# One transformer layer: recurrent mixer, convolution, grouped attention and routed experts

A Trainium2 kernel in Tile, and a series of changes to it. Each change is traced through the code, then its result is given.

The kernel normalises and modulates 256 context and 512 latent tokens, runs a recurrent mixer, a convolution branch and four groups of attention heads, and then routes tokens to sixteen experts. In the attention part a `Filler` interleaves projection work with 64 attention units: `fill` spends credits, a convolution is two columns of eight yields of 2, so 32 credits (for a split one, 16 in `early_part` and 16 in `later_part`), and `total` prices a query item like a convolution. `queries(g)` and `turn_queries(g)` each queue four transposing entries in `aside`; a `turn_keys` entry goes through a `tp` buffer into `kst`, which has two buffers. Inside `tc.manual_schedule(engines=MANUAL)` PE and SP keep the order of the code, while ACT, DVE and GpSimd may be reordered. PSUM has eight banks (the Trainium skill, PSUM — Partial Sum Buffer); beside the two of `d` they hold two buffers of `psc`, each an `sc` of two banks and a `tp` of one.

## The inputs

The reference program's inputs, by name, type and shape:

~~~text
x: float32 [1, 512, 1024]
c: float32 [1, 1024]
ctx: float32 [1, 256, 1024]
c_ctx: float32 [1024]
ada_w: float32 [1, 1024, 6144]
ada_b: float32 [1, 6144]
norm1_g: float32 [1, 1024]
norm2_g: float32 [1, 1024]
w_in: float32 [1, 1024, 12800]
hg_lb_logits: float32 [1, 2, 1024]
hg_norm_g: float32 [1, 1024]
conv_w: float32 [1, 3, 1024]
q_norm_g: float32 [1, 64]
k_norm_g: float32 [1, 64]
w_proj_a: float32 [1, 1024, 1024]
w_proj_b: float32 [1, 1024, 1024]
w_proj_c: float32 [1, 1024, 1024]
w_out: float32 [1, 1024, 1024]
router_w: float32 [1, 1024, 16]
w_gate: float32 [1, 16, 1024, 1024]
w_up: float32 [1, 16, 1024, 1024]
w_down: float32 [1, 16, 1024, 1024]
final_norm_g: float32 [1024]
~~~

## The kernel

This version passes the check below. Parts that the changes do not touch are left out, as marked.

~~~python
from contextlib import ExitStack
import numpy as np
import concourse.bass as bass
import concourse.tile as tile
from concourse import mybir
F32 = mybir.dt.float32
F32R = mybir.dt.float32r
U8 = mybir.dt.uint8
AF = mybir.ActivationFunctionType
OP = mybir.AluOpType
AX = mybir.AxisListType
PSUM = bass.MemoryType.PSUM
D = 1024
S = 512
CT = 256
NT = CT + S
KC = D // 128
HEADS = 8
EPS = 1e-6
W_Q, W_ZF, W_ZB, W_I, W_G, W_P5, W_P6, W_P7 = (i * 1024 for i in range(8))
W_AQ = 8192
W_AK = 9216
W_AV = 9472
W_GATE = 9728
NE = 16
CAP = 64
RING = 20
LASTC = ((0, 256), (256, 256), (512, 256), (768, 128), (896, 128))
WARM = (0, 0, 2, 2, 2, 1, 1, 1)
WEND = 2
LATE = 2
ORDER = ("r6 r7 r8 r9 r10 r11 r12 r13 r19 a0 r0 r1 r2 r4 r18 r3 r5 r14 r15 r16 r17 b2 b0 b1").split()
MANUAL = {mybir.EngineType.SP, mybir.EngineType.PE}
NRAW = 2
AFTER = 2
LAG = 3
STEP = (7.0, 4.3)
AHEAD = 300
PTS = 6
def body(tc, x, ctx, cvec, ada_w, ada_b, ada_b0, n1g, n2g, hgn, convw, qg, kg, fng, w_in, w_pa, w_pb, w_pc, w_out,
# ... lines 41 to 43 left out
    def opn(name, side="left", space=None, bufs=1, **kw):
        e = ExitStack()
        if space is None:
            p = e.enter_context(tc.tile_pool(name=name, bufs=bufs, side=side, **kw))
        else:
            p = e.enter_context(tc.tile_pool(name=name, bufs=bufs, space=space, **kw))
        es.push(lambda *a, e=e: e.close())
        return p, e
    const, const_e = opn("const")
    ident = const.tile([128, 128], F32, name="ident")
    identr = const.tile([128, 128], F32R, name="identr")
    eps = const.tile([128, 1], F32, name="eps")
    idle = const.tile([128, 1], F32, name="idle")
    ones = const.tile([128, 128], F32, name="ones")
    gfc = const.tile([128, KC], F32, name="gfc")
    sc0 = const.tile([128, KC], F32, name="sc0")
    iota = const.tile([128, 68], F32, name="iota")
    vecs = const.tile([128, 8, 8], F32, name="vecs")
    ab = const.tile([128, 2, 2, 8], F32, name="ab")
    ab2 = const.tile([128, 2, 8], F32, name="ab2")
    adab = const.tile([128, 2, 8], F32, name="adab")
    sel = const.tile([128, NE], F32, name="sel")
    rt = const.tile([128, KC, NE], F32, name="rt")
    sso = const.tile([128, HEADS, 4], F32, name="sso")
    ps, ps_e = opn("ps", space=PSUM, bufs=2)
    def preload(sums):
        act.activation(idle, sums, AF.Sqrt)
    def split(hi, lo, src):
        act.activation(hi, src, AF.Copy)
        dve.tensor_sub(lo, src, hi)
    sp.dma_start(ident, ident_d)
    act.dma_start(vecs[:, 0], n1g)
# ... lines 76 to 87 left out
    oK = oTp.tile([128, 4, D], F32, name="oK")
    hlp, hl_e = opn("hlp")
    hH = hlp.tile([128, KC, S], F32R, name="hH")
    hL = hlp.tile([128, KC, S], F32R, name="hL")
    hcp, hc_e = opn("hcp")
    cH = hcp.tile([128, KC, CT], F32R, name="cH")
    cL = hcp.tile([128, KC, CT], F32R, name="cL")
    st, st_e = opn("st", side="right")
    cs = st.tile([128, KC, 2], F32, name="cs")
    sp.dma_start(cs, cvec)
    sc = st.tile([128, KC, 32], F32, name="sc")
    dve.memset(sc, 0.0)
    sg0 = st.tile([128, KC, 2], F32, name="sg0")
# ... lines 101 to 103 left out
    xin = st.tile([128, 6, D], F32, name="xin")
# ... lines 105 to 107 left out
    def wraw():
        return ws.tile([128, 2048], F32, name="raw", bufs=NRAW)
    ss = st.tile([128, 6], F32, name="ss")
    xnT = st.tile([128, KC, NT], F32, name="xnT")
    for t in range(6):
        junk = st.tile([128, D], F32, name="junk")
# ... lines 114 to 121 left out
    def adaw():
        turn[0] ^= 1
        return st.tile([128, 2048], F32, name="adaw", bufs=2) if turn[0] else wraw()
    def modulation(c):
# ... lines 126 to 129 left out
        p = ps.tile([128, 512], F32, name="d")
# ... lines 131 to 134 left out
        m = st.tile([128, 256], F32, name="mod", bufs=2)
        dve.tensor_copy(m, p[:, :256])
        q = p[:, 256:260]
        for s2 in range(2):
            pe.matmul(q[:, 2 * s2:2 * s2 + 2], m[:, s2 * 128:s2 * 128 + 128], sel[:, 0:2], start=True, stop=True)
        dve.tensor_scalar(ab[:, :, 0, c], q[:, 2:4], adab[:, 1, c:c + 1], vecs[:, 0, c:c + 1], op0=OP.add, op1=OP.mult)
        dve.tensor_scalar(ab[:, :, 1, c], q[:, 0:2], adab[:, 0, c:c + 1], None, op0=OP.add)
    last_w = []
    def every2(v, k):
        o = k // 2 * 256 + k % 2
        return v[:, o:o + 255:2]
    def wblock(src, c0, n=256):
        raw = ws.tile([128, KC, n], F32, name="raw", bufs=NRAW)
        load = sp.dma_start(raw, src[:, c0:c0 + n].rearrange("(k p) n -> p k n", p=128))
        last_w.append(load)
        wh = ws.tile([128, KC, n], F32R, name="wh")
        wl = ws.tile([128, KC, n], F32R, name="wl")
        split(wh, wl, raw)
        return wh, wl
    def mm3_steps(p, lh, ll, rh, rl):
        for k in range(KC):
            pe.matmul(p, lh(k), rh(k), start=k == 0, stop=False)
            pe.matmul(p, lh(k), rl(k), start=False, stop=False)
            pe.matmul(p, ll(k), rh(k), start=False, stop=k == KC - 1)
            yield
    def mm3(*a):
        for _ in mm3_steps(*a):
            pass
    def cols(w, i):
        return (lambda k: w[0][:, k, i * 128:(i + 1) * 128]), (lambda k: w[1][:, k, i * 128:(i + 1) * 128])
    def lat_T(w, i, act_h=None, act_l=None):
        p = ps.tile([128, 512], F32, name="d")
        a, b = act_h if act_h is not None else hH, act_l if act_l is not None else hL
        mm3(p, *cols(w, i), lambda k: a[:, k], lambda k: b[:, k])
        return p
    def lat_T_steps(w, i):
        p = ps.tile([128, 512], F32, name="d")
        for _ in mm3_steps(p, *cols(w, i), lambda k: hH[:, k], lambda k: hL[:, k]):
            yield 2
        return p
    def ctx_T_steps(w, i):
        p = ps.tile([128, 512], F32, name="d")
        for _ in mm3_steps(p[:, :CT], *cols(w, i), lambda k: cH[:, k], lambda k: cL[:, k]):
            yield 1
        return p
    def tok(w, t, p):
        for _ in tok_steps(w, t, p):
            pass
    def tok_steps(w, t, p):
        h, l, o = (cH, cL, t * 128) if t < 2 else (hH, hL, (t - 2) * 128)
        return mm3_steps(p, lambda k: h[:, k, o:o + 128], lambda k: l[:, k, o:o + 128],
            lambda k: w[0][:, k], lambda k: w[1][:, k])
    pc, pc_e = opn("pc", space=PSUM, bufs=3)
    turns = 0
    for t0, n in ((0, 2), (2, 2), (4, 2)):
        for k in range(0, KC, 2):
            pt = pc.tile([128, 2, 2, 128], F32, name=("mi", "lv")[turns % 2])
            turns += 1
            for k2 in range(2):
                for t in range(2):
                    pe.transpose(pt[:, k2, t], xin[:, t0 + t, (k + k2) * 128:(k + k2 + 1) * 128], ident)
            dst = xnT[:, k:k + 2, t0 * 128:(t0 + 2) * 128]
            if turns % 3:
                dve.tensor_copy(dst, pt.rearrange("p k t c -> p k (t c)"))
            else:
                act.activation(dst, pt.rearrange("p k t c -> p k (t c)"), AF.Copy)
    pi = [pc.tile([128, 512], F32, name=n) for n in ("mi", "lv") for _ in range(3)]
    def first_block(k):
        for t in range(6):
            h_, l_, o = (cH, cL, t * 128) if t < 2 else (hH, hL, (t - 2) * 128)
            hs, ls = h_[:, k, o:o + 128], l_[:, k, o:o + 128]
            q = pi[t][:, :256]
            pe.matmul(q, hs, w[0][:, k], start=k == 0, stop=False)
            pe.matmul(q, hs, w[1][:, k], start=False, stop=False)
            pe.matmul(q, ls, w[0][:, k], start=False, stop=k == KC - 1)
    for k in range(KC):
# ... lines 211 to 213 left out
        for hi, lo, o, n, r in ((hH, hL, CT, S, 0), (cH, cL, 0, CT, 1)):
            hf = st.tile([128, S], F32, name="hf", bufs=4)
# ... lines 216 to 228 left out
    bT = bp.tile([128, KC, S], F32, name="bT")
    hg, hg_e = opn("hg", side="right", reuse_waits="tile")
    mkf = hg.tile([128, 8, 128], F32, name="mkf")
    sp.dma_start(mkf, masks_d)
    masks = hg.tile([128, 8, 128], U8, name="masks")
    pool.tensor_copy(masks, mkf)
    def hgrn_head(h, v, tt, kk, qq, qs):
        A = hg.tile([128, 4, 128], F32, name="A", bufs=2)
        ksum = hg.tile([128, S + 2], F32, name="kc", bufs=2)[:, 0:S]
        pool.tensor_add(ksum, kk[:, 0, CT:], kk[:, 1, CT:])
        p = pc.tile([128, 4, 128], F32, name="lv")
        for c in range(4):
            s = slice(c * 128, (c + 1) * 128)
            pe.matmul(p[:, c], ksum[:, s], qs[:, s], start=True, stop=True)
        act.activation(A, p, AF.Copy)
        yield
        W = S
        qo = qq.offset
        for lv in range(7):
            m = 1 << lv
            def pairs(ap):
                return ap.rearrange("p (n two m) -> p n two m", two=2, m=m)
            kc = hg.tile([128, S + 2], F32, name="kc", bufs=2)[:, 0:S]
# ... lines 252 to 254 left out
            p = pc.tile([128, 4, 128], F32, name="lv")
            for c in range(4):
                q_mix = bass.AP(tensor=qq.tensor, offset=qo + c * 128,
                                ap=[list(qq.ap[0]), [2 * m, 64 // m], [W + m, 2], [1, m]])
                pe.matmul(p[:, c], kc[:, c * 128:(c + 1) * 128], q_mix, start=True, stop=True)
            dve.copy_predicated(A, masks[:, lv:lv + 1].to_broadcast([128, 4, 128]), p)
            tf, tb = pairs(tt[:, 0]), pairs(tt[:, 1])
# ... lines 262 to 276 left out
        for i0 in (0, 5):
            for j0, n in ((0, 4), (4, 1)):
                seg = order[i0 + j0:i0 + j0 + n]
                pk = pc.tile([128, 4, 128], F32, name="mi")
                for i, (d, c) in enumerate(seg):
                    pe.transpose(pk[:, i], kk[:, d, c * 128:(c + 1) * 128], ident)
                kt = hg.tile([128, 4, 128], F32, name="kt", bufs=1)
                act.activation(kt[:, :n], pk[:, :n], AF.Copy)
                pv = pc.tile([128, 4, 128], F32, name="mi")
                for i, (d, c) in enumerate(seg):
                    pe.matmul(pv[:, i], kt[:, i], v[:, c], start=True, stop=True)
                for i, (d, c) in enumerate(seg):
                    sn = hg.tile([128, 128], F32, name=f"S{d}", bufs=5)
# ... lines 290 to 298 left out
        po = pc.tile([128, 4, 128], F32, name="mi")
        for c in range(4):
            s = slice(c * 128, (c + 1) * 128)
            pe.matmul(po[:, c], A[:, c], v[:, c + 2], start=True, stop=False)
            pe.matmul(po[:, c], qq[:, 1, s], state[0, c + 2], start=False, stop=False)
            pe.matmul(po[:, c], qq[:, 0, s], state[1, c + 2], start=False, stop=True)
        act.activation(oK[:, :, h * 128:(h + 1) * 128], po, AF.Copy)
        for c in range(4):
            jk = hg.tile([128, 128], F32, name="jk")
# ... lines 308 to 310 left out
    def pump(cost, every):
        due[0] += cost / every
        while due[0] >= 1.0 and chains:
            due[0] -= 1.0
            if next(chains[0], "end") == "end":
                chains.pop(0)
        due[0] = min(due[0], 1.0)
    def dense_head(h):
        r, i = divmod(h, 2)
        if i == 0:
            vs = [hg.tile([128, 6, 128], F32, name="v", bufs=3) for _ in range(2)]
            values_of[h], values_of[h + 1] = vs
            if r:
                w = wblock(w_in, W_I + r * 256)
                for t in range(0, 6, 2):
                    p = ps.tile([128, 2, 256], F32, name="d")
# ... lines 327 to 335 left out
        tt = hg.tile([128, 2, NT], F32, name="tt", bufs=3)
        kk = hg.tile([128, 2, NT], F32, name="kk", bufs=3)
        qq = hg.tile([128, 2, S], F32, name="qq", bufs=3)
# ... lines 339 to 348 left out
        qs = hg.tile([128, S], F32, name="qs", bufs=1)
# ... lines 350 to 357 left out
    def conv6(i, w):
        for c in range(2):
            p = yield from lat_T_steps(w, c)
            act.activation(bT[:, 2 * i + c], p, AF.Copy)
    def conv7(i, w, tmp, tag, bufs):
        for c in range(2):
            k = 2 * i + c
            p = yield from lat_T_steps(w, c)
            u = tmp.tile([128, S + 2], F32, name=tag, bufs=bufs)
            pool.memset(u[:, 0:1], 0.0)
            pool.memset(u[:, S + 1:S + 2], 0.0)
            dve.tensor_mul(u[:, 1:S + 1], p, bT[:, k])
            dve.tensor_scalar(bT[:, k], u[:, 0:S], vecs[:, 3, k:k + 1], None, op0=OP.mult)
            for j in (1, 2):
                dve.scalar_tensor_tensor(bT[:, k], u[:, j:j + S], vecs[:, 3 + j, k:k + 1], bT[:, k],
                                         op0=OP.mult, op1=OP.add)
    def conv5(i, w):
        for c in range(2):
            p = yield from lat_T_steps(w, c)
            dve.tensor_mul(bT[:, 2 * i + c], p, bT[:, 2 * i + c])
    def conv_items(i, tmp, tag, bufs):
        return [(W_P6 + i * 256, lambda w: conv6(i, w)), (W_P7 + i * 256, lambda w: conv7(i, w, tmp, tag, bufs)),
                (W_P5 + i * 256, lambda w: conv5(i, w))]
    class Filler:
        def __init__(self, items):
            self.items, self.cur, self.credit = list(items), None, 0.0
            self.w = wblock(w_in, self.items[0][0])
        def fill(self, amount):
            self.credit += amount
            while self.credit > 0 and (self.cur or self.items):
                if self.cur is None:
                    c0, fn = self.items.pop(0)
                    if c0 is None:
                        self.cur = fn()
                    else:
                        w = self.w
                        rest = [c for c, _ in self.items if c is not None]
                        self.w = wblock(w_in, rest[0]) if rest else None
                        self.cur = fn(w)
                try:
                    self.credit -= next(self.cur)
                except StopIteration:
                    self.cur = None
        def total(self):
            return sum(33 if c0 is not None else 3 for c0, _ in self.items)
        def drain(self):
            self.fill(1e9)
    early = Filler(conv_items(0, hg, "kc", 2) + conv_items(1, hg, "kc", 2))
    while chains:
        early.fill(1)
        pump(1, STEP[1])
    act.activation(sso, sso, AF.Sqrt, scale=1.0 / 128, bias=eps)
# ... lines 410 to 414 left out
    cT = cb.tile([128, KC, S], F32, name="cT")
    kv, kv_e = opn("kv", side="right", reuse_waits="tile")
    kn = kv.tile([128, 6, 4, 64], F32, name="kn")
    va = kv.tile([128, 6, 256], F32, name="va")
    ropeq = kv.tile([128, 4, 4, 32], F32, name="ropeq")
    kt_, kt_e = opn("ktmp", side="right", reuse_waits="tile")
    cst = kt_.tile([128, 2, 4, 32], F32, name="cst")
    gq = kt_.tile([128, 64], F32, name="gq")
    gk = kt_.tile([128, 64], F32, name="gk")
    ropek = kt_.tile([128, 4, 4, 32], F32, name="ropek")
# ... lines 425 to 433 left out
    kf = kt_.tile([128, 6, 4, 64], F32, name="kf")
    ssk = kt_.tile([128, 6, 4], F32, name="ssk")
    for t in range(0, 6, 2):
        p = ps.tile([128, 2, 256], F32, name="d")
# ... lines 438 to 440 left out
        sq = kt_.tile([128, 2, 4, 64], F32, name="sq", bufs=2)
# ... lines 442 to 445 left out
    def rope(out_v, in_v, tab, nt, tmp, nh=4):
        shape = [128, nt, nh, 32]
        x1, x2 = in_v[:, :, :, 0::2], in_v[:, :, :, 1::2]
        tb = [tab[:, i][:, :, None, :].to_broadcast(shape) for i in range(4)]
        ta = [tmp.tile(shape, F32, name=f"rope{i}") for i in range(4)]
        dve.tensor_mul(ta[0], x1, tb[0])
        pool.tensor_mul(ta[1], x2, tb[1])
        dve.tensor_sub(out_v[:, :, :, 0:32], ta[0], ta[1])
        dve.tensor_mul(ta[2], x1, tb[2])
        pool.tensor_mul(ta[3], x2, tb[3])
        dve.tensor_add(out_v[:, :, :, 32:64], ta[2], ta[3])
# ... lines 457 to 462 left out
    for t in range(0, 6, 2):
        p = ps.tile([128, 2, 256], F32, name="d")
# ... lines 465 to 472 left out
    def queries(g, w):
        kst = at.tile([128, 2, NT], F32R, name="kst", bufs=2)
        ksps = []
        for t0 in (0, 3):
            ksp = at.tile([128, 3, 2, 128], F32R, name="spl", bufs=2)
            src = kn[:, t0:t0 + 3, g, :]
            for r in range(2):
                act.activation(ksp[:, :, 0, r * 64:r * 64 + 64], src, AF.Copy)
                dve.tensor_sub(ksp[:, :, 1, r * 64:r * 64 + 64], src, ksp[:, :, 0, 0:64])
            ksps.append(ksp)
        qsps[g], qfs = [], []
        ssq = at.tile([128, 2, 2, 4], F32, name="ssq", bufs=2)
        def turn_keys(i):
            hl, j = divmod(i, 2)
            tp = psc.tile([128, 4, 128], F32R, name="tp")
            for t in range(3):
                pe.transpose(tp[:, t], ksps[j][:, t, hl], identr)
            act.activation(kst[:, hl, j * 384:j * 384 + 384], tp[:, 0:3].rearrange("p t c -> p (t c)").bitcast(F32),
                           AF.Copy)
        aside.extend([lambda i=i: turn_keys(i) for i in range(4)])
        for half in range(2):
            p = ps.tile([128, 2, 256], F32, name="d")
# ... lines 495 to 497 left out
            qf = at.tile([128, 2, 4, 64], F32, name="qf", bufs=2)
            qfs.append(qf)
            act.activation(qf.rearrange("p t h d -> p t (h d)"), p, AF.Copy)
            sq = at.tile([128, 2, 4, 64], F32, name="qsq")
# ... lines 502 to 505 left out
        for half, qf in enumerate(qfs):
            dve.tensor_mul(qf, qf, ssq[:, half, :, :, None].to_broadcast([128, 2, 4, 64]))
            qo = at.tile([128, 2, 4, 64], F32, name="qsq")
            rope(qo, qf, ropeq[:, :, 2 * half:2 * half + 2], 2, at)
            qsp = at.tile([128, 2, 4, 128], F32R, name="spl", bufs=2)
# ... lines 511 to 513 left out
    def turn_queries(g):
        qst = at.tile([128, 4, S], F32R, name="qst", bufs=2)
        def turn(half, hp):
            p = psc.tile([128, 4, 128], F32R, name="tp")
            for h2 in range(2):
                for t in range(2):
                    pe.transpose(p[:, 2 * h2 + t], qsps[g][half][:, t, 2 * hp + h2], identr)
            act.activation(qst[:, 2 * hp:2 * hp + 2, half * 256:half * 256 + 256],
                           p.rearrange("p (h t) c -> p h (t c)", t=2).bitcast(F32), AF.Copy)
            if half and hp:
                qsts[g] = qst
        aside.extend([lambda i=i: turn(i // 2, i % 2) for i in range(4)])
        return iter(())
    qsps, aside = {}, []
    units = [(g, hp, qt, hh) for g in range(4) for hp in range(2) for qt in range(4) for hh in range(2)]
    ev, pv, owed = {}, {}, []
    def scores(u):
        g, hp, qt, hh = units[u]
        if qt == 0 and hh == 0:
            dens[g, hp] = at.tile([128, 4, 2], F32, name="den", bufs=2)
        p = psc.tile([128, 2, 512], F32, name="sc")
        ql = qsts[g][:, 2 * hp + hh, qt * 128:qt * 128 + 128]
        for b, n in ((0, 512), (1, 256)):
            pe.matmul(p[:, b, :n], ql, ksts[g][:, 0, b * 512:b * 512 + n], start=True, stop=False)
            pe.matmul(p[:, b, :n], ql, ksts[g][:, 1, b * 512:b * 512 + n], start=False, stop=True)
        pf = p.rearrange("p a b -> p (a b)")[:, :NT]
        mx = at.tile([128, 1], F32, name="mx", bufs=4)
        dve.tensor_reduce(mx, pf, axis=AX.X, op=OP.max, negate=True)
        e = at.tile([128, NT], F32, name="e", bufs=2)
        act.activation(e, pf, AF.Exp, bias=mx, accum_out=dens[g, hp][:, qt, hh:hh + 1])
        ev[u] = e
    def turn_probs(u):
        e = ev.pop(u)
        pt = at.tile([128, 6, 128], F32, name="pt", bufs=PTS)
        for t0, n in ((0, 4), (4, 2)):
            tp = psc.tile([128, 4, 128], F32, name="tp")
            for t in range(n):
                pe.transpose(tp[:, t], e[:, (t0 + t) * 128:(t0 + t + 1) * 128], ident)
            if t0:
                dve.tensor_copy(pt[:, t0:t0 + n], tp[:, :n])
            else:
                act.activation(pt[:, t0:t0 + n], tp[:, :n], AF.Copy)
        pv[u] = pt
    def values(u):
        g, hp, qt, _ = units[u]
        av = psc.tile([128, 2, 128], F32, name="tp")
        for i, last in enumerate((u - 2, u)):
            pts = [pv.pop(last - 1), pv.pop(last)]
            for t in range(6):
                for hh in range(2):
# ... lines 564 to 566 left out
        if qt == 3:
            den = dens[g, hp]
            dve.reciprocal(den, den)
            rx = at.tile([128, 4, 2, 64], F32, name="rx")
            dve.tensor_copy(rx, den[:, :, :, None].to_broadcast([128, 4, 2, 64]))
            def divide():
                tp = psc.tile([128, 4, 128], F32, name="tp")
                for q in range(4):
                    pe.transpose(tp[:, q], rx[:, q].rearrange("p a b -> p (a b)"), ident)
                dve.tensor_mul(cT[:, 2 * g + hp], cT[:, 2 * g + hp], tp.rearrange("p a b -> p (a b)"))
            owed.append(divide)
    def q_items(g):
        return (W_AQ + g * 256, lambda w: queries(g, w)), (None, lambda: turn_queries(g))
    parts = []
    def early_part(c, w):
        it = c[1](w)
        parts.append(it)
        for _ in range(KC):
            yield next(it)
    def later_part():
        yield from parts.pop()
    c2, c3 = conv_items(2, at, "u", 1), conv_items(3, at, "u", 1)
    mm0, turn0 = q_items(0)
    first = Filler([mm0, c2[0], turn0])
    first.fill(33)
    for _ in range(4):
        first.fill(4)
        aside.pop(0)()
    first.drain()
    for _ in range(4):
        aside.pop(0)()
    fill_items = []
    for g, c in ((1, c2[1]), (2, c2[2]), (3, c3[0])):
        mm, turn = q_items(g)
        fill_items += [mm, (c[0], lambda w, c=c: early_part(c, w)), turn, (None, later_part)]
    fl = Filler(fill_items + c3[1:])
    def core(fn, u):
        with tc.high_priority(offset=AHEAD):
            fn(u)
    with tc.manual_schedule(engines=MANUAL):
        core(scores, 0)
        core(scores, 1)
        share = fl.total() / len(units)
        for u in range(len(units)):
            core(turn_probs, u)
            if u + 2 < len(units):
                while units[u + 2][0] not in qsts:
                    if aside:
                        aside.pop(0)()
                    fl.fill(1)
                core(scores, u + 2)
            fl.fill(share / 2)
            if owed:
                owed.pop()()
            elif aside:
                aside.pop(0)()
                fl.fill(1)
            if u % 4 == 0 and u:
                core(values, u - 1)
            fl.fill(share / 2)
        core(values, len(units) - 1)
        fl.fill(3)
        owed.pop()()
        fl.drain()
    at_e.close()
    kv_e.close()
# ... lines 633 to 637 left out
    def by2(v):
        return v.rearrange("p (m q a) -> p m a q", q=128, a=2)
    def column(src, put, by=lambda v: v.rearrange("p (k q) -> p k q", q=128)):
        col = sgp.tile([128, KC], F32, name="col", bufs=2)
        for h in range(2):
            p = ps.tile([128, 512], F32, name="d")
            pe.matmul(p, ones, src[:, h * 512:(h + 1) * 512], start=True, stop=True)
            dg = sgp.tile([128, S], F32, name="sg").rearrange("p (k q) -> p k q", q=128)
            v = by(p)
# ... lines 647 to 653 left out
    def ada_more():
        if not todo:
            return
        g, k = todo.pop(0)
        w = wraw()
        sp.dma_start(w, ada_w[k * 128:(k + 1) * 128, g * 2048:(g + 1) * 2048])
        if k == 0:
            accs[g] = acp.tile([128, 2048], F32, name="acc")
            ab_r = acp.tile([1, 2048], F32, name="abr")
# ... lines 663 to 676 left out
    def gate_rows(src):
        for h in range(2):
            p = ps.tile([128, 512], F32, name="d")
            pe.matmul(p, ones, src[:, h * 512:(h + 1) * 512], start=True, stop=True)
            act.activation(gb_a[:, h * 512:(h + 1) * 512], p, AF.Copy)
    later = []
    yp, y_e = opn("yp", reuse_waits="tile")
    y = yp.tile([128, KC, S], F32, name="y")
    brp, br_e = opn("brp", reuse_waits="tile", bufs=KC)
    sgp, sg_e = opn("sgp", reuse_waits="tile", bufs=2)
    gb_a = sgp.tile([128, D], F32, name="gb_a", bufs=1)
    def br_tiles(get):
        hs, ls = [], []
        for k in range(KC):
            h = brp.tile([128, S], F32R, name="brh")
            l = brp.tile([128, S], F32R, name="brl")
            split(h, l, get(k))
            hs.append(h)
            ls.append(l)
        return hs, ls
    def branch(b, w_p, get):
        hs = ls = None
        for j2 in range(4):
            wg = wblock(w_in, W_GATE + b * 1024 + j2 * 256)
            sgs = []
            for i in range(2):
                p = lat_T(wg, i)
                sg = sgp.tile([128, S], F32, name="sg")
# ... lines 705 to 711 left out
            for i in range(2):
                j = 2 * j2 + i
                p = ps.tile([128, 512], F32, name="d")
# ... lines 715 to 717 left out
                else:
                    dve.tensor_mul(sgs[i], p, sgs[i])
                    pool.tensor_add(y[:, j], y[:, j], sgs[i])
            while later:
                later.pop(0)()
    branch(2, w_pc, lambda k: cT[:, k])
    branch(1, w_pb, lambda k: bT[:, k])
# ... lines 725 to 728 left out
    x1 = xp.tile([128, 4, D], F32, name="x1")
    gsp, gs_e = opn("gsp", side="right", reuse_waits="tile")
    gs = gsp.tile([128, HEADS, S], F32, name="gs")
    for j2 in range(4):
        w = wblock(w_in, W_G + j2 * 256)
        for i in range(2):
            h = 2 * j2 + i
            p = lat_T(w, i)
            sg = sgp.tile([128, S], F32, name="sg")
            act.activation(sg, p, AF.Sigmoid)
            dve.tensor_mul(gs[:, h], sg, p)
    def a_lat(h):
        v = oK[:, :, h * 128:(h + 1) * 128]
        dve.tensor_mul(v, v, sso[:, h, :, None].to_broadcast([128, 4, 128]))
        p = pl.tile([128, 4, 128], F32, name="tp")
        for c in range(4):
            pe.transpose(p[:, c], v[:, c], ident)
        dve.scalar_tensor_tensor(gs[:, h], p.rearrange("p a b -> p (a b)"), vecs[:, 2, h:h + 1], gs[:, h],
                                 op0=OP.mult, op1=OP.mult)
        return gs[:, h]
# ... lines 749 to 752 left out
    def spread(col, dst, tmp):
        for h in range(2):
            p = ps.tile([128, 4, 128], F32, name="d")
            dg = tmp.tile([128, 4, 128], F32, name="oh", bufs=2)
            dve.tensor_mul(dg, ident[:, None, :].to_broadcast([128, 4, 128]),
                           col[:, 4 * h:4 * h + 4, None].to_broadcast([128, 4, 128]))
            for c in range(4):
                pe.matmul(p[:, c], ones, dg[:, c], start=True, stop=True)
            act.activation(dst[:, h * 512:(h + 1) * 512], p.rearrange("p a b -> p (a b)"), AF.Copy)
    ysplit = br_tiles(lambda k: y[:, k])
    ssp = wo.tile([128, 4, 4], F32, name="ssp")
    ss2 = xp.tile([128, 4], F32, name="ss2")
    facts = xp.tile([128, 4, NE + 2], F32, name="aff")
    aff = facts[:, :, :NE]
    dram, dram_e = opn("xd", space=bass.MemoryType.DRAM)
    xd = dram.tile([S, D], F32, name="xd")
    ra = wo.tile([128, KC, 32], F32, name="ra")
    dve.memset(ra, 0.0)
    dve.tensor_mul(ra[:, :, :NE], rt, ab2[:, 0, :, None].to_broadcast([128, KC, NE]))
    rk = wo.tile([128, NE, KC], F32, name="rk")
    dve.tensor_mul(rk, rt.rearrange("p k e -> p e k"), ab2[:, 1, None, :].to_broadcast([128, NE, KC]))
    rs = wo.tile([128, NE], F32, name="rs")
    dve.tensor_reduce(rs, rk, axis=AX.X, op=OP.add)
    rb = wo.tile([128, NE], F32, name="rb")
    pb = ps.tile([128, 512], F32, name="d")
    pe.matmul(pb[:, :NE], ones, rs, start=True, stop=True)
    dve.tensor_copy(rb, pb[:, :NE])
    pr_, pr_e = opn("pr", space=PSUM, bufs=1)
    lg = [pr_.tile([128, 2, 128], F32, name=f"lg{t}") for t in range(2)]
    pend = []
    def partial_logits(j2, t):
        tp = pr_.tile([128, 2, 2, 128], F32, name="tp", bufs=2)
        for kk in range(2):
            for i in range(2):
                pe.transpose(tp[:, kk, i], every2(x1[:, t + i], 2 * j2 + kk), ident)
        xT = wo.tile([128, 2, 2, 128], F32, name="xT", bufs=3)
        act.activation(xT, tp, AF.Copy)
        for kk in range(2):
            k = 2 * j2 + kk
            o = 32 * (k % 4)
            pe.matmul(lg[t // 2][o:o + 32], ra[:, k], xT[:, kk], start=k < 4, stop=k >= 4)
    for j2 in range(4):
        w = wblock(w_out, j2 * 256)
        cs_ = slice(j2 * 256, j2 * 256 + 256)
        xr = wo.tile([128, 4, 256], F32, name="xr", bufs=2)
        act.dma_start(xr, x[:, cs_].rearrange("(t p) n -> p t n", p=128))
        for t in range(0, 4, 2):
            p = ps.tile([128, 2, 256], F32, name="d")
# ... lines 801 to 804 left out
            xt = wo.tile([128, 2, 256], F32, name="xt", bufs=2)
            dve.tensor_mul(xt, p, gb_a[:, None, cs_].to_broadcast([128, 2, 256]))
            dve.tensor_add(x1[:, t:t + 2, cs_], xt, xr[:, t:t + 2])
            if pend:
                partial_logits(*pend.pop())
            pend.append((j2, t))
            for i in range(2):
                jk = wo.tile([128, 256], F32, name="jk", bufs=2)
                act.activation(jk, x1[:, t + i, cs_], AF.Square, accum_out=ssp[:, t + i, j2:j2 + 1])
            if (j2, t) == (3, 0):
                preload(ssp[:, 0, 3:4])
    partial_logits(*pend.pop())
    for t in range(4):
        sp.dma_start(xd[t * 128:(t + 1) * 128], x1[:, t])
# ... lines 819 to 823 left out
    pl4 = pr_.tile([128, 4, NE], F32, name="tp", bufs=2)
    for t in range(2):
        lgs = wo.tile([128, 2, 128], F32, name="lgs", bufs=2)
        dve.tensor_copy(lgs, lg[t])
        for i in range(2):
            pe.matmul(pl4[:, 2 * t + i], lgs[:, i], sel, start=True, stop=True)
    dve.tensor_mul(aff, pl4, ss2[:, :, None].to_broadcast([128, 4, NE]))
    dve.tensor_add(aff, aff, rb[:, None, :].to_broadcast([128, 4, NE]))
# ... lines 832 to 842 left out
    wsel = sm.tile([128, NE // 2], F32, name="wsel")
    norm = sm.tile([128, NE // 2], F32, name="norm")
    slot = sm.tile([128, 4, NE], F32, name="slot")
    mx = sm.tile([128, 4], F32, name="rmx")
# ... lines 847 to 866 left out
    def more(n):
        for src in wsrc[len(loaded):len(loaded) + n]:
            i = len(loaded)
            name = ORDER[i] if i < len(ORDER) else ring[(i - len(ORDER)) % RING]
            t = slots[name].tile(list(src.shape), F32, name="mw")
            sp.dma_start(t, src)
            if len(src.shape) == 2:
                t = t.rearrange("p (a f) -> p a f", a=2)
            loaded.append(t)
    def nxt():
        i = used[0]
        used[0] += 1
        free[0] += i >= len(ORDER) or ORDER[i][0] == "r"
        return loaded[i]
    def refill():
        more(free[0])
        free[0] = 0
    with tc.issue_after(last_w[-1].ins):
        more(len(ORDER))
    dve.tensor_reduce(mx, aff, axis=AX.X, op=OP.max)
    dve.tensor_sub(aff, aff, mx[:, :, None].to_broadcast([128, 4, NE]))
# ... lines 888 to 891 left out
    pa = ps.tile([128, S], F32, name="d")
    for t in range(4):
        pe.transpose(pa[:NE, t * 128:(t + 1) * 128], aff[:, t], ident)
    rows = ma.tile([128, KC, 2 * CAP], F32, name="xT").rearrange("p k c -> p (k c)")
    wk, msk = rows[:NE, :S], rows[:NE, S:]
    dve.tensor_copy(wk, pa[:NE])
    one16 = ma.tile([128, 4, 2 * CAP], F32, name="ohs").rearrange("p t c -> p (t c)")[:NE]
    pool.memset(one16, 1.0)
    warm = ps.tile([128, S], F32, name="d")
    tops = [sm.tile([128, 8], F32, name=f"m8{i}") for i in range(CAP // 8)]
    for m8 in tops:
        pool.memset(m8, 0.0)
    def keep_warm(n, src):
        for _ in range(n):
            pe.matmul(warm[:8], src, x1[:, 0, :S], start=True, stop=True)
    for r in range(CAP // 8):
        m8 = tops[r]
# ... lines 909 to 912 left out
    pos = ma.tile([128, 4, 2 * CAP], F32, name="oh", bufs=2).rearrange("p t c -> p (t c)")[:NE]
    dve.tensor_tensor_scan(pos, one16, msk, 0.0, OP.mult, OP.add)
    chosen = sm.tile([128, 4, NE], F32, name="chosen")
    p = ps.tile([128, 2, 4, NE], F32, name="d")
    for i, src in enumerate((msk, pos)):
        for t in range(4):
            pe.transpose(p[:, i, t], src[:, t * 128:(t + 1) * 128], ident[:NE, :NE])
    act.activation(chosen, p[:, 0], AF.Copy)
    dve.tensor_mul(slot, p[:, 1], chosen)
# ... lines 922 to 926 left out
    def one_hot(pr):
        e0 = 2 * pr
        ohf = ma.tile([128, 4, 2 * CAP], F32, name="oh", bufs=2)
        oh = ohf.bitcast(F32R)
        shape = [128, 4, 2, CAP]
        dve.tensor_tensor(oh.rearrange("p t (e c) -> p t e c", e=2), slot[:, :, e0:e0 + 2, None].to_broadcast(shape),
                          iota[:, None, None, 0:64].to_broadcast(shape), op=OP.is_equal)
        hot[pr] = oh, ohf
    def scaled(pr):
        ohs = ma.tile([128, 4, 2 * CAP], F32, name="ohs")
        dve.tensor_mul(ohs, hot[pr][1], ss2[:, :, None].to_broadcast([128, 4, 2 * CAP]))
        xs[pr] = ma.tile([128, KC, 2 * CAP], F32, name="xT"), ohs
    def evict(xT, p, k, on_act):
        if on_act:
            act.activation(xT[:, k], p, AF.Identity, scale=ab2[:, 0, k:k + 1], bias=ab2[:, 1, k:k + 1])
        else:
            dve.tensor_scalar(xT[:, k], p, ab2[:, 0, k:k + 1], ab2[:, 1, k:k + 1], op0=OP.mult, op1=OP.add)
    def pick(pr, k0, p, on_act):
        xT, ohs = xs[pr]
        n = p.shape[1]
        for i in range(n):
            for t in range(4):
                pe.matmul(p[:, i], every2(x1[:, t], k0 + i), ohs[:, t], start=t == 0, stop=t == 3)
        for i in range(n):
            evict(xT, p[:, i], k0 + i, on_act)
    def fetch(pr):
        xg = mb.tile([128, D], F32, name="hid")
        pool.indirect_dma_start(xg, None, xd, bass.IndirectOffsetOnAxis(ap=which.pop(pr), axis=0))
        dve.tensor_scalar(xg, xg, norm[:, pr:pr + 1], None, op0=OP.mult)
        fetched[pr] = xg
    def turn_rows(pr):
        xg = fetched.pop(pr)
        p = pm.tile([128, 2, 4, 128], F32, name="py")
        xT = ma.tile([128, KC, 2 * CAP], F32, name="xT")
        for k in range(KC):
            pe.transpose(p[:, k // 4, k % 4], every2(xg, k), ident)
        for k in range(4):
            evict(xT, p[:, 0, k], k, False)
            evict(xT, p[:, 1, k], k + 4, True)
        xs[pr] = xT, None
    def weights(pr):
        e0 = 2 * pr
        ohf = hot[pr][1]
        pw = ps.tile([128, NE + 2], F32, name="d")
        for t in range(4):
            pe.matmul(pw, ohf[:, t], facts[:, t], start=t == 0, stop=t == 3)
        if pr > 1:
            which[pr] = sm.tile([128, 1], mybir.dt.uint32, name="which", bufs=2)
            dve.tensor_copy(which[pr], pw[:, NE:NE + 1])
            dve.tensor_copy(norm[:, pr:pr + 1], pw[:, NE + 1:NE + 2])
        for e in range(2):
            h = slice(64 * e, 64 * e + 64)
            dve.tensor_copy(wsel[h, pr:pr + 1], pw[h, e0 + e:e0 + e + 1])
    def by_slot(pr):
        oT_t = mc.tile([128, S], F32R, name="ohT", bufs=2)
        tp = ps.tile([128, 4, 128], F32R, name="d")
        oh = hot.pop(pr)[0]
        for t in range(4):
            pe.transpose(tp[:, t], oh[:, t], identr)
        act.activation(oT_t, tp.rearrange("p a b -> p (a b)").bitcast(F32), AF.Copy)
        return oT_t
    def scatter(pr, oT_t, yH, yL, n, place):
        for hf_ in range(2):
            sl = slice(hf_ * 512, hf_ * 512 + 512)
            for t in range(0, 4, n):
                p = place(t)
                for i in range(n):
                    o = (t + i) * 128
                    pe.matmul(p[:, i], oT_t[:, o:o + 128], yH[:, sl], start=True, stop=False)
                    pe.matmul(p[:, i], oT_t[:, o:o + 128], yL[hf_], start=False, stop=True)
                if pr == 0:
                    dve.tensor_copy(acc[:, t:t + n, sl], p)
                else:
                    dve.tensor_add(acc[:, t:t + n, sl], acc[:, t:t + n, sl], p)
    def pair_chunks(kk, dst, src):
        wt = nxt(), nxt()
        for k2 in range(2):
            k = 2 * kk + k2
            for hf_ in range(2):
                for e in range(2):
                    pe.matmul(dst[64 * e:64 * e + 64, hf_], src[:, k, 64 * e:64 * e + 64],
                              wt[e][:, k2, hf_ * 512:hf_ * 512 + 512], start=k == 0, stop=k == KC - 1)
        refill()
    def early(k0):
        pick(0, k0, ps.tile([128, 2, 128], F32, name="d"), False)
    with tc.manual_schedule(engines={mybir.EngineType.DVE}):
        one_hot(0)
        scaled(0)
        early(0)
    turned = {}
    waiting = None
    for pr in range(NE // 2):
        last = pr == NE // 2 - 1
        pg = pm.tile([128, 2, 512], F32, name="pg")
        pu = pm.tile([128, 2, 512], F32, name="pu")
        for kk in range(4):
            if kk and pr == 0:
                early(2 * kk)
            for po in (pg, pu):
                pair_chunks(kk, po, xs[pr][0])
            if pr == 0 and kk == 3:
                one_hot(1)
# ... lines 1029 to 1031 left out
            if last and kk == 0:
                scatter(*waiting, 1, lambda t: ps.tile([128, 1, 512], F32, name="d"))
            if last and kk == LATE:
                n = len(loaded) - len(ORDER)
                vt, jk = [slots[ring[(n + i) % RING]].tile([128, 2, D], F32, name="mw") for i in range(2)]
# ... lines 1037 to 1048 left out
        hid = mb.tile([128, D], F32, name="hid")
        act.activation(hid, pg.rearrange("p a b -> p (a b)"), AF.Silu)
        dve.tensor_mul(hid, hid, pu.rearrange("p a b -> p (a b)"))
        if pr == 0:
            scaled(1)
            pn = pm.tile([128, 2, 4, 128], F32, name="py")
            pick(1, 0, pn[:, 0], False)
            pick(1, 4, pn[:, 1], True)
            weights(0)
            weights(1)
        elif pr + 2 < NE // 2:
            weights(pr + 2)
        hT = mb.tile([128, KC, 128], F32, name="hT")
        for h4 in range(2):
            tp = ps.tile([128, 4, 128], F32, name="d")
# ... lines 1064 to 1067 left out
        if not last and waiting:
            scatter(*waiting, 2, lambda t: pm.tile([128, 2, 512], F32, name=("pg", "pu")[t // 2]))
# ... lines 1070 to 1072 left out
        py = pm.tile([128, 2, 512], F32, name="py")
        if last:
            break
        for kk in range(4):
            pair_chunks(kk, py, hT)
        if pr == 0:
            for e in once["b"][::-1]:
                e.close()
            mc, _ = opn("mc", side="right", reuse_waits="tile")
            acc = mc.tile([128, 4, D], F32, name="moe")
# ... lines 1083 to 1086 left out
        yt = mb.tile([128, D], F32, name="hid")
        yH = mb.tile([128, D], F32R, name="hT")
        yL = [mc.tile([128, 512], F32R, name="yL", bufs=2) for _ in range(2)]
        for hf_ in range(2):
            sl = slice(hf_ * 512, hf_ * 512 + 512)
            dve.tensor_scalar(yt[:, sl], py[:, hf_], wsel[:, pr:pr + 1], None, op0=OP.mult)
            split(yH[:, sl], yL[hf_], yt[:, sl])
        waiting = pr, turned.pop(pr), yH, yL
        if 0 < pr < NE // 2 - 2:
            fetch(pr + 2)
    oT_t = turned.pop(pr)
    sfp = sm.tile([128, 4, len(LASTC)], F32, name="sfp")
    sf = sm.tile([128, 4], F32, name="sf")
    yt = mb.tile([128, D], F32, name="hid")
    yH, yL = [mc.tile([128, 512], F32R, name="yL", bufs=2) for _ in range(2)]
    banks = (py[:, 0], pg[:, 0], pu[:, 0], py[:, 1], pg[:, 1])
    def column_block(cb):
        c0, n = LASTC[cb]
        sl = slice(c0, c0 + n)
        zl = slice(256 * (cb % 2), 256 * (cb % 2) + n)
        wt = (nxt(), nxt())
        for k in range(KC):
            for e in range(2):
                pe.matmul(banks[cb][64 * e:64 * e + 64, :n], hT[:, k, 64 * e:64 * e + 64], wt[e][:, k],
                          start=k == 0, stop=k == KC - 1)
        dve.scalar_tensor_tensor(yt[:, sl], banks[cb][:, :n], wsel[:, pr:pr + 1], gb_f[:, sl], op0=OP.mult, op1=OP.mult)
        split(yH[:, zl], yL[:, zl], yt[:, sl])
    def add_block(cb):
# ... lines 1115 to 1117 left out
        for t in range(0, 4, 2):
            p = ps.tile([128, 2, 256], F32, name="d")[:, :, :n]
            for i in range(2):
                o = (t + i) * 128
                pe.matmul(p[:, i], oT_t[:, o:o + 128], yH[:, zl], start=True, stop=False)
                pe.matmul(p[:, i], oT_t[:, o:o + 128], yL[:, zl], start=False, stop=True)
            dve.tensor_add(x1[:, t:t + 2, sl], x1[:, t:t + 2, sl], p)
            for i in range(2):
# ... lines 1126 to 1144 left out
def layout(inp):
    f = {k: np.ascontiguousarray(np.asarray(v)) for k, v in inp.items()}
    def pp(v):
        return v.reshape(8, 128).T
# ... lines 1149 to 1182 left out
    a["iota_d"] = np.concatenate([np.tile(np.arange(1, 65), (128, 1)), np.arange(512).reshape(4, 128).T],
                                 axis=1).astype(np.float32)
    return {k: np.ascontiguousarray(v) for k, v in a.items()}
_ORDER = ["x", "ctx", "cvec", "ada_w", "ada_b", "ada_b0", "n1g", "n2g", "hgn", "convw", "qg", "kg", "fng", "w_in", "w_pa",
          "w_pb", "w_pc", "w_out", "router", "w_gate", "w_up", "w_down", "ident_d", "masks_d", "cos_d", "sin_d",
          "iota_d"]
def kernel(**inputs):
# ... lines 1190 to 1194 left out
    for n in _ORDER:
        arrays[f"in_{n}_dram"] = lay[n]
        args[n] = nc.dram_tensor(f"in_{n}_dram", lay[n].shape, mybir.dt.from_np(lay[n].dtype),
                                 kind="ExternalInput").ap()
    args["out"] = nc.dram_tensor("out_0_dram", (1, S, D), F32, kind="ExternalOutput").ap()
# ... lines 1200 to 1205 left out
~~~

## The check

Each version is built for the chip and then run in the instruction-level simulator with its race detector on. The run must end, and the outputs must be finite and agree with the reference within bounds. A version can fail by a data race (a PSUM bank conflict among them), a semaphore race, a deadlock, NaN or inf, wrong values, a read of memory that it has not written, or a refusal by the build. The simulator fills memory that was never written with NaN and refuses most reads of bytes that still belong to an earlier tile. Tile gives a tile its slot at its first write; tiles of one tag take their slots in the order in which the code first writes them, while other ready work may be reordered; a deadlock over slots is found when the kernel is built.

## Change 1, to the kernel above

~~~diff
--- before.py
+++ after.py
@@ -593,8 +593,6 @@
         first.fill(4)
         aside.pop(0)()
     first.drain()
-    for _ in range(4):
-        aside.pop(0)()
     fill_items = []
     for g, c in ((1, c2[1]), (2, c2[2]), (3, c3[0])):
         mm, turn = q_items(g)
@@ -604,8 +602,13 @@
         with tc.high_priority(offset=AHEAD):
             fn(u)
     with tc.manual_schedule(engines=MANUAL):
+        for _ in range(4):
+            aside.pop(0)()
+            fl.fill(1)
         core(scores, 0)
+        fl.fill(4)
         core(scores, 1)
+        fl.fill(4)
         share = fl.total() / len(units)
         for u in range(len(units)):
             core(turn_probs, u)
~~~

The change moves the four `turn_queries(0)` turns from before `fl` is built into the manual schedule, each followed by `fl.fill(1)`, and adds `fl.fill(4)` after each of the first two `scores` calls. Two things are to be checked: whether the `ksp` tiles of `queries(1)` get `spl` slots while `qsps[0]` is still being turned, and whether the four pops set `qsts[0]` before `scores` reads it.

`spl` has two buffers, both with `qsps[0]` when the first `fl.fill(1)` starts `queries(1)`. Its `ksp` writes are ACT and DVE work and wait. Of the `spl` tiles the turns' transposes read only `qsps[0]`, and the PE steps between them are projection matmuls into `d`. Nothing that PE meets before the fourth turn needs a `ksp`, so both buffers come free.

`first.drain()` leaves four turns at the head of `aside`; `queries(1)` appends its keys behind them. The four pops take the turns, and the last sets `qsts[0]` before `core(scores, 0)`.

The pace matters too. Group 2's `kst` needs group 0's buffer, read until unit 15 (iteration 13); group 3's needs group 1's, read until unit 31 (iteration 29). Iteration 0 starts at 12 credits with `share` 249/64 = 3.89. `queries(2)` starts past 64, in iteration 11; its first key is popped in 13, after `scores`. `queries(3)` starts past 128, in 26; one key, in 28, precedes unit 31. It holds one `tp`, and the other carries PE to `scores`.

Verdict: it passes the check.

Result: the version passed the check.

## Change 2, on top of change 1

~~~diff
--- before.py
+++ after.py
@@ -598,6 +598,9 @@
         mm, turn = q_items(g)
         fill_items += [mm, (c[0], lambda w, c=c: early_part(c, w)), turn, (None, later_part)]
     fl = Filler(fill_items + c3[1:])
+    for _ in range(4):
+        fl.fill(4)
+        aside.pop(0)()
     def core(fn, u):
         with tc.high_priority(offset=AHEAD):
             fn(u)
@@ -608,7 +611,7 @@
         core(scores, 0)
         fl.fill(4)
         core(scores, 1)
-        fl.fill(4)
+        fl.fill(5)
         share = fl.total() / len(units)
         for u in range(len(units)):
             core(turn_probs, u)
~~~

The change adds four rounds of `fl.fill(4)` and an `aside` pop before the manual schedule, and raises the fill after `scores` of unit 1 to 5. Two things are to be checked: whether `aside` still holds four entries for the pops inside the manual schedule, and whether the `ksp` tiles of `queries(1)`, first written before the turns of `qsps[0]`, can get their `spl` slots.

`first.drain()` leaves four query turns in `aside`. The first new `fl.fill(4)` starts `queries(1)`, which appends four `turn_keys`. The new pops take the turns and set `qsts[0]`; the four pops inside the schedule each find a key entry.

`spl` has two buffers, both with `qsps[0]`. The new rounds stand outside the manual schedule, and the turns' transposes wait for nothing of `queries(1)`, so they run and hand both buffers to `ksp`.

The pace decides. Iteration 0 starts at 29 credits, `aside` empty, `share` 249/64 = 3.89. The total passes 48 in iteration 4, so group 1's turns go in 5 to 8; it passes 64 in 8, where `queries(2)` queues its keys. Iteration 9 pops `divide`, 10 and 11 pop two keys. They fill both `tp` buffers, and their ACT copies need a third `kst` while groups 0 and 1 hold both. Group 0's is freed by `scores` of units 14 and 15, but iteration 12 opens with `turn_probs`, which needs a `tp`. `tp` waits for `kst`, `kst` for `scores`, and `scores` stands behind `tp` on PE.

Verdict: it deadlocks.

Result: the version deadlocked.

~~~text
DeadlockException: Deadlock detected!
Tile u_6918 (needed by I-6919, InstMemset from kernel.py::367) is waiting for a slot of tag 'u' (without tag= or offset=, a tile's tag is its name) of pool 'at' (bufs=1); all of that tag's slots are held by u_6774.
Tile wh_5686 (needed by I-5688, InstActivation from kernel.py::72) is waiting for a slot of tag 'wh' (without tag= or offset=, a tile's tag is its name) of pool 'ws' (bufs=2); all of that tag's slots are held by wh_5024, wh_5300.
Tile raw_6348 (needed by I-6349, InstDMACopy from kernel.py::148) is waiting for a slot of tag 'raw' (without tag= or offset=, a tile's tag is its name) of pool 'ws' (bufs=2); all of that tag's slots are held by raw_5684, raw_5969.
[cut]
~~~

## Change 3, on top of change 1

~~~diff
--- before.py
+++ after.py
@@ -602,13 +602,14 @@
         with tc.high_priority(offset=AHEAD):
             fn(u)
     with tc.manual_schedule(engines=MANUAL):
-        for _ in range(4):
+        while aside:
+            fl.fill(4)
             aside.pop(0)()
-            fl.fill(1)
+        fl.fill(2)
         core(scores, 0)
         fl.fill(4)
         core(scores, 1)
-        fl.fill(4)
+        fl.fill(5)
         share = fl.total() / len(units)
         for u in range(len(units)):
             core(turn_probs, u)
~~~

The change replaces the four fixed pops by a loop that calls `fl.fill(4)` and pops until `aside` is empty, then adds `fl.fill(2)` and raises a later fill to 5. Two things are to be checked: whether the loop ends with `qsts[0]` set before `scores`, and whether PE's manual order lets `qsps[0]`, then `ksps` of group 1, release the `spl` slots that later tiles need.

`aside` holds four query turns when the schedule opens. The first `fl.fill(4)` starts `queries(1)`, which appends four `turn_keys`, so the loop runs eight times. Its fourth pop sets `qsts[0]`, its eighth empties `aside`, and both precede `core(scores, 0)`.

On PE the first four pops read `qsps[0]` and the next four read group 1's `ksps`; the projection steps between need neither. The two `spl` buffers pass from `qsps[0]` to `ksp` and on.

The loop has spent 32 credits, though, and 2, 4 and 5 make 43 at iteration 0, with `share` 216/64 = 3.375. The total passes 48 in iteration 1, so group 1's turns go in 1 to 4. It passes 64 in iteration 5, where `queries(2)` queues its keys; 5 and 6 pop two. They take both `tp` buffers, and their ACT copies need a third `kst` while groups 0 and 1 hold both. Group 0's is still to be read by `scores` of units 9 to 15. Iteration 7 puts `turn_probs` before `scores` of unit 9, and PE waits there for a `tp`: a closed circle.

Verdict: it deadlocks.

Result: the version deadlocked.

~~~text
DeadlockException: Deadlock detected!
Tile u_6979 (needed by I-6980, InstMemset from kernel.py::367) is waiting for a slot of tag 'u' (without tag= or offset=, a tile's tag is its name) of pool 'at' (bufs=1); all of that tag's slots are held by u_6820.
Tile wh_5645 (needed by I-5647, InstActivation from kernel.py::72) is waiting for a slot of tag 'wh' (without tag= or offset=, a tile's tag is its name) of pool 'ws' (bufs=2); all of that tag's slots are held by wh_4985, wh_5245.
Tile kst_5249 (needed by I-5272, InstActivation from kernel.py::490) is waiting for a slot of tag 'kst' (without tag= or offset=, a tile's tag is its name) of pool 'at' (bufs=2); all of that tag's slots are held by kst_4548, kst_4787.
[cut]
~~~

## Change 4, to the kernel above

~~~diff
--- before.py
+++ after.py
@@ -593,19 +593,23 @@
         first.fill(4)
         aside.pop(0)()
     first.drain()
-    for _ in range(4):
-        aside.pop(0)()
     fill_items = []
     for g, c in ((1, c2[1]), (2, c2[2]), (3, c3[0])):
         mm, turn = q_items(g)
         fill_items += [mm, (c[0], lambda w, c=c: early_part(c, w)), turn, (None, later_part)]
     fl = Filler(fill_items + c3[1:])
+    for _ in range(4):
+        fl.fill(4)
+        aside.pop(0)()
     def core(fn, u):
         with tc.high_priority(offset=AHEAD):
             fn(u)
     with tc.manual_schedule(engines=MANUAL):
+        fl.fill(2)
         core(scores, 0)
+        fl.fill(4)
         core(scores, 1)
+        fl.fill(5)
         share = fl.total() / len(units)
         for u in range(len(units)):
             core(turn_probs, u)
~~~

The change moves the four `turn_queries(0)` turns after the construction of `fl`, each preceded by `fl.fill(4)`, and adds fills of 2, 4 and 5 around the first two `scores` calls. Two things are to be checked: whether the pops take the query turns that set `qsts[0]`, and whether `ksp` of `queries(1)`, written in code before those turns read `qsps[0]`, can get `spl` slots.

`first.drain()` leaves four query turns in `aside`. The first `fl.fill(4)` starts `queries(1)`, which appends four `turn_keys` behind them. The four pops take the turns, and the last sets `qsts[0]` before `core(scores, 0)`.

`spl` has two buffers, both with `qsps[0]`. The `ksp` writes on ACT and DVE wait, while the turns' transposes, outside the manual schedule, need no `ksp`. They run and free both buffers.

The pace decides. Fills of 16, 2, 4 and 5 make 27 credits at iteration 0, with `share` 249/64 = 3.89. Group 1's keys go in iterations 0 to 3. The total passes 48 in 4, so its turns go in 4 to 7, and it passes 64 in 7, where `queries(2)` starts. Iteration 8 pops a key of group 2, 9 pops `divide`, 10 pops a second key. Both `tp` buffers now wait for ACT copies into a third `kst`, and groups 0 and 1 hold both. Group 0's needs `scores` of units 13 to 15. In iteration 11 `turn_probs` precedes unit 13 and needs a `tp`, so PE stops and no buffer comes free.

Verdict: it deadlocks.

Result: the version deadlocked.

~~~text
DeadlockException: Deadlock detected!
Tile wh_5666 (needed by I-5668, InstActivation from kernel.py::72) is waiting for a slot of tag 'wh' (without tag= or offset=, a tile's tag is its name) of pool 'ws' (bufs=2); all of that tag's slots are held by wh_5029, wh_5286.
Tile kst_5290 (needed by I-5342, InstActivation from kernel.py::490) is waiting for a slot of tag 'kst' (without tag= or offset=, a tile's tag is its name) of pool 'at' (bufs=2); all of that tag's slots are held by kst_4548, kst_4785.
Tile u_6892 (needed by I-6893, InstMemset from kernel.py::367) is waiting for a slot of tag 'u' (without tag= or offset=, a tile's tag is its name) of pool 'at' (bufs=1); all of that tag's slots are held by u_6745.
[cut]
~~~

## Change 5, on top of change 1

~~~diff
--- before.py
+++ after.py
@@ -598,6 +598,9 @@
         mm, turn = q_items(g)
         fill_items += [mm, (c[0], lambda w, c=c: early_part(c, w)), turn, (None, later_part)]
     fl = Filler(fill_items + c3[1:])
+    for _ in range(4):
+        fl.fill(4)
+        aside.pop(0)()
     def core(fn, u):
         with tc.high_priority(offset=AHEAD):
             fn(u)
~~~

The change inserts four rounds of `fl.fill(4)` and an `aside` pop before the manual schedule, leaving the pops and fills inside it as they are. Two things are to be checked: whether `ksp` of `queries(1)` can take its `spl` slots when its first write precedes the turns of `qsps[0]` in code, and whether all eight pops find an entry in `aside`.

`spl` has two buffers, both with `qsps[0]` when the first inserted `fl.fill(4)` starts `queries(1)`. The `ksp` writes wait on ACT and DVE. The query turns read no `ksp`, stand outside the manual schedule and run past the waiting writes, so both buffers come free.

`aside` has four turns from `first.drain()` plus four `turn_keys` from `queries(1)`: eight entries for eight pops, turns first.

The early work shifts the pace. Credits are 16 before the schedule, 20 after its pops and 28 at iteration 0, with `aside` empty and `share` 249/64 = 3.89. The total passes 48 in iteration 5, so group 1's turns go in 5 to 8, and it passes 64 in 8, where `queries(2)` queues its keys. Iteration 9 pops `divide`; 10 and 11 pop two keys. These fill both `tp` buffers, and their ACT copies ask for a third `kst` while groups 0 and 1 hold both. Group 0's is released by `scores` of units 14 and 15. Iteration 12 begins with `turn_probs`, which needs a `tp`; PE keeps code order, so those `scores` are never reached.

Verdict: it deadlocks.

Result: the version deadlocked.

~~~text
DeadlockException: Deadlock detected!
Tile wh_5686 (needed by I-5688, InstActivation from kernel.py::72) is waiting for a slot of tag 'wh' (without tag= or offset=, a tile's tag is its name) of pool 'ws' (bufs=2); all of that tag's slots are held by wh_5044, wh_5300.
Tile u_6938 (needed by I-6939, InstMemset from kernel.py::367) is waiting for a slot of tag 'u' (without tag= or offset=, a tile's tag is its name) of pool 'at' (bufs=1); all of that tag's slots are held by u_6794.
Tile raw_6348 (needed by I-6349, InstDMACopy from kernel.py::148) is waiting for a slot of tag 'raw' (without tag= or offset=, a tile's tag is its name) of pool 'ws' (bufs=2); all of that tag's slots are held by raw_5684, raw_5963.
[cut]
~~~

## Change 6, to the kernel above

~~~diff
--- before.py
+++ after.py
@@ -604,8 +604,14 @@
         with tc.high_priority(offset=AHEAD):
             fn(u)
     with tc.manual_schedule(engines=MANUAL):
+        while aside:
+            fl.fill(4)
+            aside.pop(0)()
+        fl.fill(2)
         core(scores, 0)
+        fl.fill(4)
         core(scores, 1)
+        fl.fill(5)
         share = fl.total() / len(units)
         for u in range(len(units)):
             core(turn_probs, u)
~~~

The change adds, at the start of the manual schedule, a loop that fills and pops while `aside` is non-empty, then fills of 2, 4 and 5 around the first two `scores` calls. Two things are to be checked: whether the loop ends with `aside` and `qsts[0]` as `scores` needs them, and whether `queries(1)`, begun earlier, gets its `spl`, `qf` and `d` slots in PE's manual order.

`queries(0)` queued four `turn_keys`, popped in the rounds after `first.fill(33)`; `first.drain()` queued four turns, popped by the next loop, and the last set `qsts[0]`. Building `fl` loads weights but starts no item. `aside` is therefore empty at the new `while`, and its body never runs.

`queries(1)` starts in `fl.fill(2)`. The turns of `qsps[0]` stand earlier in the code, so both `spl` buffers come free for `ksp`. Each half takes one of two `d` buffers, and its ACT copy takes one of two `qf`; group 0's `qf` work also precedes the schedule, so PE's order holds none of it.

For the pace, iteration 0 starts at 11 credits with `share` 249/64 = 3.89. `queries(2)` starts past 64, in iteration 11, and its first key is popped in 13, after `scores` of unit 15 has read group 0's `kst`. `queries(3)` starts past 128, in 26. One key, in 28, precedes unit 31 and waits for group 1's `kst` in one `tp` buffer; the other serves `values` and `turn_probs`, so PE reaches unit 31.

Verdict: it passes the check.

Result: the version passed the check.

## Change 7, to the kernel above

~~~diff
--- before.py
+++ after.py
@@ -600,6 +600,9 @@
         mm, turn = q_items(g)
         fill_items += [mm, (c[0], lambda w, c=c: early_part(c, w)), turn, (None, later_part)]
     fl = Filler(fill_items + c3[1:])
+    for _ in range(4):
+        fl.fill(4)
+        aside.pop(0)()
     def core(fn, u):
         with tc.high_priority(offset=AHEAD):
             fn(u)
~~~

The change adds four rounds of `fl.fill(4)` and an `aside` pop after `fl` is built and before the manual schedule begins. Two things are to be checked: whether the first `fl.fill(4)` puts four entries into the emptied `aside`, and whether `kst` and the `spl` tiles of group 1 can take their slots this early while group 0's `kst` is still needed by `scores`.

Eight pops before `fl` is built take group 0's four keys and four turns, so `aside` is empty. The first `fl.fill(4)` starts `queries(1)`, whose `aside.extend` runs ahead of its projection steps and queues four `turn_keys`. The four rounds pop exactly those.

The turns that read `qsps[0]` stand earlier, so both `spl` buffers come free for `ksp`. `kst` has two buffers: group 0 keeps one for its `scores`, group 1 takes the other, and the ACT copies out of `tp` finish without waiting for any unit.

A third `kst` must not be asked for too soon. Iteration 0 starts at 16 credits, `aside` empty, `share` 249/64 = 3.89, so iteration 7 ends at 47.1. Group 1's turns are queued past 48, in 8, and `queries(2)` starts past 64, in 11. Its first key is popped in 13, after `scores` of unit 15, the last reader of group 0's `kst`. `queries(3)` starts past 128, in 26; one key, in 28, precedes unit 31 in 29. It holds one `tp`, and the other lets PE reach that unit.

Verdict: it passes the check.

Result: the version passed the check.
